# A change to a kernel

A Trainium2 kernel in Tile for eight cores. Each change is traced through the code before it is run; then its result is given, and at the end why.

## The inputs

From the reference program:

~~~python
D_MODEL = 1024
BATCH = 1
SEQ = 512
DEPTH = 1
FOX_HEADS = 8
FOX_HEAD_DIM = 64
FOX_WIDTH = FOX_HEADS * FOX_HEAD_DIM
Q_BLOCK = 128
SSD_HEADS = 8
SSD_HEAD_DIM = 64
SSD_WIDTH = SSD_HEADS * SSD_HEAD_DIM
SSD_GROUPS = 2
SSD_STATE = 64
SSD_CONV = 4
SSD_CHUNK = 128
SSD_CONV_DIM = SSD_WIDTH + 2 * SSD_GROUPS * SSD_STATE
S5_GROUP = 16
S5_WIDTH = 512
S5_GROUPS = S5_WIDTH // S5_GROUP
S5_STATE = 64
D_FF = 2816
FFN_CONV = 3
N_BRANCH = 3
BRANCH_WIDTH = 512
ALPHA = (2 * DEPTH) ** 0.25
BETA = (8 * DEPTH) ** -0.25
LN_EPS = 1e-5
RMS_EPS = 1e-5
D_IN_PROJ = 3 * FOX_WIDTH + FOX_HEADS + SSD_WIDTH + SSD_CONV_DIM + SSD_HEADS + S5_WIDTH + N_BRANCH * D_MODEL
kernel_name = "fox_ssd_s5_gated_hybrid_deepnorm"
_first_inputs = setup_float32
_narrow_inputs = setup_float32
~~~

The reference program's inputs, by name, type and shape, before any split over the cores:

~~~text
x: bfloat16 [1, 512, 1024]
w_in: bfloat16 [1, 1024, 6416]
fox_f_bias: bfloat16 [1, 8]
ssd_conv_w: bfloat16 [1, 4, 768]
ssd_conv_b: bfloat16 [1, 768]
ssd_dt_bias: bfloat16 [1, 8]
ssd_a_log: bfloat16 [1, 8]
ssd_d: bfloat16 [1, 8]
ssd_norm_w: bfloat16 [1, 512]
s5_a_re: bfloat16 [1, 32, 64]
s5_a_im: bfloat16 [1, 32, 64]
s5_b_re: bfloat16 [1, 32, 64, 16]
s5_b_im: bfloat16 [1, 32, 64, 16]
s5_c_re: bfloat16 [1, 32, 16, 64]
s5_c_im: bfloat16 [1, 32, 16, 64]
s5_log_step: bfloat16 [1, 32]
s5_d: bfloat16 [1, 512]
s5_w_glu: bfloat16 [1, 512, 512]
s5_b_glu: bfloat16 [1, 512]
w_branch: bfloat16 [1, 3, 512, 1024]
b_gate: bfloat16 [1, 3, 1024]
w_out: bfloat16 [1, 1024, 1024]
ln1_g: bfloat16 [1, 1024]
ln1_b: bfloat16 [1, 1024]
ffn_w_up: bfloat16 [1, 1024, 5632]
ffn_conv_w: bfloat16 [1, 3, 5632]
ffn_conv_b: bfloat16 [1, 5632]
ffn_w_down: bfloat16 [1, 2816, 1024]
ln2_g: bfloat16 [1, 1024]
ln2_b: bfloat16 [1, 1024]
~~~

## The kernel

This version passes the check below. Parts that the changes do not touch are left out, as marked.

~~~python
import math
import ml_dtypes
import numpy as np
import concourse.bass as bass
from concourse import mybir
F32 = mybir.dt.float32
BF = mybir.dt.bfloat16
A = mybir.AluOpType
AF = mybir.ActivationFunctionType
AX = mybir.AxisListType
ALL8 = ("core_a", "core_b", "hbm")
GROUPS = [list(range(8))]
O_Q, O_K, O_V, O_F, O_Z, O_X, O_DT, O_U, O_G = 0, 512, 1024, 1536, 1544, 2056, 2824, 2832, 3344
DFF = 2816
ALPHA = 2.0 ** 0.25
MAGIC = 12582912.0
def input_shard_spec():
    return {
        "fox_f_bias": (None, ALL8),
        "ssd_dt_bias": (None, ALL8),
        "ssd_a_log": (None, ALL8),
        "ssd_d": (None, ALL8),
# ... lines 23 to 34 left out
def _const_table():
# ... lines 36 to 40 left out
    dvec = np.tile(np.arange(9), (128, 1))
    cvec = np.tile(np.arange(64), (128, 1))
    sgn = np.where(p < 64, 1.0, -1.0)[:, None]
    gmask = np.stack([(p // 16 == g) for g in range(4)], 1)
# ... lines 45 to 50 left out
def kernel(tc, ins, outs):
    nc = tc.nc
    V, S, G, T, Y = nc.vector, nc.scalar, nc.gpsimd, nc.tensor, nc.sync
    out = outs[0][0]
    x, w_in = ins["x"][0], ins["w_in"][0]
    pid = nc.partition_id()
# ... lines 57 to 61 left out
    ET = mybir.EngineType
    with st:
# ... lines 64 to 72 left out
        TAGS = {"xs": "big_a", "ro": "big_a", "ncm": "big_b", "rx": "big_b"}
        def tl(shape, dt, name):
            if name in W32:
                return sb.tile(shape, dt, name=name, tag="w32", bufs=14)
            if name in W16:
                return sb.tile(shape, dt, name=name, tag="w16", bufs=8)
            if name in TAGS:
                return sb.tile(shape, dt, name=name, tag=TAGS[name])
            return sb.tile(shape, dt, name=name)
        def ps(dt=F32, n=512):
            return pp.tile([128, n], dt, name="ps", tag="ps", bufs=6)
        def acc():
            return pp.tile([128, 512], F32, name="acc", tag="acc", bufs=2)
# ... lines 86 to 92 left out
        w3 = w_in.rearrange("(k p) c -> p k c", p=128)
        w_fd = tl([128, 8, 2], BF, "w_fd")
        wall = sb.tile([128, 7, 8, 128], BF, name="wall", tag="big16a")
        w_uc, w_xb, w_qk, w_vz = [wall[:, i] for i in range(4)]
        w_g = [wall[:, 4 + r] for r in range(3)]
        grp = pid // 4
        colb = tl([128, 21], BF, "colb")
        brow = tl([1, 3, 64], BF, "brow")
        m8 = tl([128, 8], F32, "m8")
        cw = ins["ssd_conv_w"][0].rearrange("k c -> c k")
        cb = ins["ssd_conv_b"]
        one = lambda n: ins[n][0].rearrange("(c o) -> c o", o=1)
        def wcol(q, dst, off, n=64):
            q.dma_start(out=dst, in_=w3[:, :, bass.ds(off, n)])
        V.memset(colb[:], 0.0)
        with nc.allow_non_contiguous_dma(reason="small parameters"):
            S.dma_start(out=ct[:], in_=ctab[:, :])
            G.dma_start(out=ls[:], in_=ins["s5_log_step"][0].partition_broadcast(128))
            Y.dma_start(out=xs[:, 0, :], in_=xr[:, 0, :])
            Y.dma_start(out=xs[:, 1, :], in_=xr[:, 1, :])
            for i, nm in enumerate(("s5_a_re", "s5_a_im")):
                S.dma_start(out=sar[:, i], in_=ins[nm][0].unsqueeze(1).to_broadcast([4, 2, 64]))
            for i, off in enumerate((O_F, O_DT)):
                S.dma_start(out=w_fd[:, :, i:i + 1], in_=w3[:, :, bass.ds(off + pid, 1)])
            G.dma_start(out=colb[0:64, 0:1], in_=ins["fox_f_bias"][0].partition_broadcast(64))
            G.dma_start(out=colb[64:128, 0:1], in_=ins["ssd_dt_bias"][0].partition_broadcast(64))
            Y.dma_start(out=xs[:, 2, :], in_=xr[:, 2, :])
            Y.dma_start(out=xs[:, 3, :], in_=xr[:, 3, :])
            G.dma_start(out=colb[:, 1:2], in_=ins["ssd_a_log"][0].partition_broadcast(128))
            G.dma_start(out=colb[64:128, 13:17], in_=cw[bass.ds(640 + grp * 64, 64), :])
            G.dma_start(out=colb[0:64, 9:13], in_=cw[bass.ds(pid * 64, 64), :])
            G.dma_start(out=colb[64:128, 9:13], in_=cw[bass.ds(512 + grp * 64, 64), :])
            wcol(Y, w_uc[:, :, 0:64], O_U + pid * 64)
            wcol(Y, w_uc[:, :, 64:128], O_X + 640 + grp * 64)
            wcol(Y, w_xb[:, :, 0:64], O_X + pid * 64)
            wcol(Y, w_xb[:, :, 64:128], O_X + 512 + grp * 64)
            for i, nm in enumerate(("s5_b_re", "s5_b_im")):
                G.dma_start(out=b1[64 * i:64 * i + 64], in_=ins[nm][0].rearrange("g n h -> n g h"))
            G.dma_start(out=brow[:, 0, :], in_=cb[:, bass.ds(pid * 64, 64)])
            G.dma_start(out=brow[:, 1:3, :], in_=cb[:, 512:768].rearrange("o (t s) -> o t s", t=2)[:, :, bass.ds(grp * 64, 64)])
            wcol(Y, w_qk[:, :, 0:64], O_Q + pid * 64)
            wcol(Y, w_qk[:, :, 64:128], O_K + pid * 64)
            for i, nm in enumerate(("s5_c_re", "s5_c_im")):
                Y.dma_start(out=cn1[:, i, :], in_=ins[nm][0].rearrange("g h n -> (g h) n"))
            wcol(Y, w_vz[:, :, 0:64], O_V + pid * 64)
            wcol(Y, w_vz[:, :, 64:128], O_Z + pid * 64)
            G.dma_start(out=colb[0:64, 5:6], in_=one("s5_d"))
            G.dma_start(out=colb[0:64, 2:3], in_=ins["ssd_d"][0].partition_broadcast(64))
            for r in range(3):
                wcol(Y, w_g[r], O_G + r * 1024 + pid * 128, 128)
            Y.dma_start(out=colb[:, 6:9], in_=ins["b_gate"][0].rearrange("r d -> d r"))
            Y.dma_start(out=colb[64:128, 3:4], in_=one("ssd_norm_w"))
            Y.dma_start(out=colb[:, 17:21], in_=ins["s5_b_glu"][0].rearrange("(q a) -> q a", a=4))
            Y.dma_start(out=m8[:], in_=mtab[bass.ds(pid, 1), :].partition_broadcast(128))
        wg = tl([128, 4, 512], BF, "wg")
        Y.dma_start(out=wg[:], in_=ins["s5_w_glu"][0].rearrange("(q a) c -> q a c", a=4))
        wab = tl([128, 3, 4, 128], BF, "wab")
        Y.dma_start(out=wab[:], in_=ins["w_branch"][0].rearrange("b (q a) c -> q b a c", a=4))
        wo = tl([128, 8, 1024], BF, "wo")
        Y.dma_start(out=wo[:], in_=ins["w_out"][0].rearrange("(k p) c -> p k c", p=128))
        xres = tl([128, 512], BF, "xres")
        for h in range(2):
            Y.dma_start(out=xres[64 * h:64 * h + 64], in_=x[bass.ds(pid * 64, 64), 512 * h:512 * h + 512])
        lnp = tl([128, 4, 512], BF, "lnp")
        for i, nm in enumerate(("ln1_g", "ln1_b", "ln2_g", "ln2_b")):
            for h in range(2):
                Y.dma_start(out=lnp[64 * h:64 * h + 64, i, :],
                            in_=ins[nm][0, 512 * h:512 * h + 512].partition_broadcast(64))
        MS = (128, 128, 96)
        fcr = tl([4, 2, 352], BF, "fcr")
        for h in range(2):
            Y.dma_start(out=fcr[0:3, h, :], in_=ins["ffn_conv_w"][0][:, bass.ds(DFF * h + pid * 352, 352)])
            Y.dma_start(out=fcr[3:4, h, :], in_=ins["ffn_conv_b"][:, bass.ds(DFF * h + pid * 352, 352)])
        wu = tl([128, 8, 704], BF, "wu")
        wu3 = ins["ffn_w_up"][0].rearrange("(k p) c -> p k c", p=128)
        wdv = ins["ffn_w_down"][0].rearrange("(r c) d -> c r d", r=8)
        wdt = [None] * 3
        def load_down(m, wt=None):
            wdt[m] = sb.tile([128, 8, 1024], BF, name=f"wd{m}", tag=("wd0", "big16a", "big16b")[m])
            if wt is None:
                Y.dma_start(out=wdt[m][0:MS[m]], in_=wdv[128 * m:128 * m + MS[m]])
                return
            with tc.issue_after(wt.ins):
                G.dma_start(out=wdt[m][0:MS[m]], in_=wdv[128 * m:128 * m + MS[m]])
        for h in range(2):
            Y.dma_start(out=wu[:, :, 352 * h:352 * h + 352], in_=wu3[:, :, bass.ds(DFF * h + pid * 352, 352)])
        load_down(0)
        def cst(i):
            return ct[:, offs[i][0]:offs[i][1]]
        idb, mask_t, mask_q, pairb, dvec, cvec, sgnb, nsgnb, gmaskb = [cst(i) for i in range(9)]
        oneb = tl([128, 512], BF, "oneb")
        V.memset(oneb[:], 1.0)
        def keep_warm(n):
            wps = ps()
            for _ in range(n):
                T.matmul(wps[:], lhsT=oneb[:, 0:128], rhs=oneb[:], start=True, stop=True)
        keep_warm(5)
        nhalf = tl([128, 4], F32, "nhalf")
# ... lines 191 to 195 left out
        onesr = tl([128, 512], F32, "onesr")
# ... lines 197 to 201 left out
        dec = tl([128, 4, 64], F32, "dec")
# ... lines 203 to 205 left out
        V.tensor_copy(sg6[:], ct[:, offs[6][0]:offs[8][1]])
        sgn, nsgn, gmask = sg6[:, 0:1], sg6[:, 1:2], sg6[:, 2:6]
        xtg = sb.tile([128, 16, 512], BF, name="xtg", tag="big16b")
        xT = xtg[:, 0:8, :]
        tg = xtg[0:64, 8:16, :].rearrange("p (g y) l -> p g (y l)", g=4)
        def xt_pe(b):
            tp = ps(BF, 1024)
            for k in range(8):
                T.transpose(tp[:, k * 128:k * 128 + 128], xs[:, b, k * 128:k * 128 + 128], idb)
            return tp[:].rearrange("p (k r) -> p k r", k=8)
        def xt_copy(b, tv):
            V.tensor_copy(xT[:, 0:4, b * 128:b * 128 + 128], tv[:, 0:4, :])
            S.copy(xT[:, 4:8, b * 128:b * 128 + 128], tv[:, 4:8, :])
        def frac(dst, src, tmp):
            V.tensor_scalar(tmp, src, MAGIC, MAGIC, op0=A.add, op1=A.subtract)
            V.tensor_tensor(dst, src, tmp, op=A.subtract)
        step = tl([128, 4], F32, "step")
        S.activation(step[:], ls[:], AF.Exp)
        tv0 = xt_pe(0)
        sps = ps(BF, 1024)
        for i in range(2):
            T.transpose(sps[:, 4 * i:4 * i + 4], sar[:, i].rearrange("g t n -> g (t n)"), idb[0:4, 0:4])
# ... lines 228 to 232 left out
        tv3 = xt_pe(3)
# ... lines 234 to 245 left out
        mag = tl([128, 4, 9], F32, "mag")
# ... lines 247 to 252 left out
        xt_copy(2, tv2)
        S.activation(mag[:], tmp_m[:], AF.Exp)
        frac(t8[:], t8[:], tq[:])
        ang = tl([128, 2, 292], F32, "ang")
        angt = tl([128, 2, 292], F32, "angt")
        a_s = ang[:, 1, 0:36].rearrange("p (g d) -> p g d", g=4)
        a_c = ang[:, 1, 36:292].rearrange("p (g c) -> p g c", g=4)
        w_fdr = tl([128, 8, 128], BF, "w_fdr")
        def rep(i):
            V.tensor_copy(w_fdr[:, :, 64 * i:64 * i + 64], w_fd[:, :, i:i + 1].to_broadcast([128, 8, 64]))
        rep(0)
        xt_copy(3, tv3)
        rep(1)
        na = tl([128, 1], F32, "na")
        S.activation(na[:], colb[:, 1:2], AF.Exp)
        def proj(w):
            o = ps()
            for k in range(8):
                T.matmul(o[:], lhsT=w[:, k, :], rhs=xT[:, k, :], start=(k == 0), stop=(k == 7))
            return o
        fd = proj(w_fdr)
        V.tensor_tensor(a_s, turn[:].unsqueeze(2).to_broadcast([128, 4, 9]), dv_b, op=A.mult)
        V.tensor_tensor(a_c, t8[:].unsqueeze(2).to_broadcast([128, 4, 64]),
                        cvec.unsqueeze(1).to_broadcast([128, 4, 64]), op=A.mult)
# ... lines 277 to 284 left out
        V.tensor_tensor(den, t0, t1, op=A.add)
        V.reciprocal(den, den)
        V.tensor_scalar(na[:], na[:], -1.0, None, op0=A.mult)
        V.tensor_copy(dec[:], mag[:, :, 8:9].to_broadcast([128, 4, 64]))
        V.memset(dec[:, :, 0:1], 0.0)
        sp = tl([128, 512], F32, "sp")
        S.activation(sp[:], fd[:], AF.Softplus, scale=nsgn, bias=sb0[:])
        uc = proj(w_uc)
        dgx = tl([128, 4, 128], BF, "dgx")
        dgc = tl([128, 4, 64], BF, "dgc")
        V.tensor_tensor(dgc[64:128], idb[64:128, 64:128].unsqueeze(1).to_broadcast([64, 4, 64]),
                        colb[64:128, 13:17].unsqueeze(2).to_broadcast([64, 4, 64]), op=A.mult)
        V.tensor_tensor(dgx[:], idb.unsqueeze(1).to_broadcast([128, 4, 128]),
                        colb[:, 9:13].unsqueeze(2).to_broadcast([128, 4, 128]), op=A.mult)
        junk = tl([1, 2], F32, "junk")
        S.activation(junk[:], nhalf[0:1, 0:2], AF.Silu)
        cs = tl([128, 2, 292], F32, "cs")
        S.activation(cs[:], ang[:], AF.Sin, scale=6.283185)
        COS, SIN = cs[:, 0, 36:292], cs[:, 1, 36:292]
        cum = tl([128, 512], F32, "cum")
        V.tensor_tensor_scan(cum[:], onesr[:], sp[:], 0.0, op0=A.mult, op1=A.add)
        cfb = tl([128, 512], F32, "cfb")
        ab = tl([128, 512], F32, "ab")
        for h in range(2):
            sl = slice(64 * h, 64 * h + 64)
# ... lines 310 to 314 left out
        for i in range(4):
            G.tensor_tensor(ncm[:, i, 128 * i:128 * i + 128], cfb[:, 128 * i:128 * i + 128], mask_q, op=A.add)
            if i > 0:
                G.tensor_copy(ncm[:, i, 0:128 * i], cfb[:, 0:128 * i])
        ucb = tl([128, 512], BF, "ucb")
        S.copy(ucb[:], uc[:])
        u = ucb[0:64]
        xb = proj(w_xb)
        xbb = tl([128, 512], BF, "xbb")
        S.copy(xbb[:], xb[:])
        def conv(lhs, src, m, b0):
            o = ps()
            T.matmul(o[0:m, :], lhsT=lhs[:, 3, :], rhs=src, start=True, stop=False, skip_group_check=True)
            for k in (1, 2, 3):
                T.matmul(o[0:m, k:512], lhsT=lhs[:, 3 - k, :], rhs=src[:, 0:512 - k], start=False, stop=False,
                         skip_group_check=True)
            T.matmul(o[0:m, :], lhsT=brow[0:1, b0:b0 + m // 64, :].rearrange("o t c -> o (t c)"), rhs=oneb[0:1, :],
                     start=False, stop=True, skip_group_check=True)
            return o
        cps = ps(BF, 1024)
        T.transpose(cps[:, 0:64], cn1[:].rearrange("p t n -> p (t n)"), idb[0:64, 0:64])
        T.transpose(cps[0:64, 64:128], cn1[:, 1, :], idb[0:64, 0:64])
        T.transpose(cps[64:128, 64:128], cn1[:, 0, :], idb[0:64, 0:64])
        cc = conv(dgc[64:128], ucb[64:128], 64, 2)
        qk = proj(w_qk)
        c2 = tl([64, 512], BF, "c2")
        bm2 = tl([64, 512], BF, "bm2")
        xs2 = tl([64, 512], BF, "xs2")
        S.activation(c2[:], cc[0:64, :], AF.Silu)
        b2s = tl([128, 4, 16], F32, "b2s")
        V.tensor_scalar(b2s[0:64], b1[64:128], -1.0, None, op0=A.mult)
        V.tensor_copy(b2s[64:128], b1[0:64])
        PQ = tl([128, 2, 4, 9], F32, "PQ")
        V.tensor_tensor(PQ[:], cs[:, :, 0:36].rearrange("p t (g d) -> p t g d", g=4),
                        mag[:].unsqueeze(1).to_broadcast([128, 2, 4, 9]), op=A.mult)
        p1, q1 = PQ[:, 0, :, 1], PQ[:, 1, :, 1]
        V.tensor_scalar(nre, p1, -1.0, None, op0=A.add)
        V.tensor_tensor(t1, q1, aim[:], op=A.mult)
# ... lines 353 to 355 left out
        V.tensor_tensor(t0, t0, t1, op=A.add)
        V.tensor_tensor(t2, t2, t3, op=A.subtract)
        V.tensor_tensor(kre, t0, den, op=A.mult)
        V.tensor_tensor(kim, t2, den, op=A.mult)
        kre_b = kre.unsqueeze(2).to_broadcast([128, 4, 16])
        kim_b = kim.unsqueeze(2).to_broadcast([128, 4, 16])
        bb = tl([128, 2, 4, 16], F32, "bb")
# ... lines 363 to 368 left out
        V.tensor_tensor(bb[:, 1], bb[:, 1], tb[:, 1], op=A.subtract)
        bad = tl([128, 8, 4, 16], BF, "bad")
        bt1 = tl([128, 8, 4, 16], F32, "bt1")
        bt2 = tl([128, 8, 4, 16], F32, "bt2")
        def dgh(ap):
            return ap.rearrange("p g d -> p d g")[:, 0:8, :].unsqueeze(3).to_broadcast([128, 8, 4, 16])
        def bgh(ap):
            return ap.unsqueeze(1).to_broadcast([128, 8, 4, 16])
        V.tensor_tensor(bt1[:], dgh(PQ[:, 0]), bgh(bb[:, 0]), op=A.mult)
        V.tensor_tensor(bt2[:], dgh(PQ[:, 1]), bgh(bb[:, 1]), op=A.mult)
        V.tensor_copy(bbp[:].rearrange("p (g x) -> p g x", x=80)[:, :, 0:16], bb[:, 0])
        V.tensor_tensor(bad[:], bt1[:], bt2[:], op=A.add)
        c12 = tl([128, 2, 64], F32, "c12")
        V.tensor_scalar(c12[:, 0], cps[:, 0:64], sgn, None, op0=A.mult)
# ... lines 383 to 385 left out
        for (dst, i) in ((ct1, 0), (ct2, 1)):
            G.tensor_tensor(dst[:], PQ[:, i].unsqueeze(3).to_broadcast([128, 4, 9, 16]),
                            c12[:, i].rearrange("p (g h) -> p g h", g=4).unsqueeze(2).to_broadcast([128, 4, 9, 16]),
                            op=A.mult)
        am = tl([128, 4, 128], F32, "am")
        G.tensor_tensor(am[:], ab[:].rearrange("p (b l) -> p b l", b=4),
                        mask_t.unsqueeze(1).to_broadcast([128, 4, 128]), op=A.add)
        cx = conv(dgx, xbb[:], 128, 0)
        qT = tl([64, 512], BF, "qT")
        kT = tl([64, 512], BF, "kT")
        S.activation(qT[:], qk[0:64, :], AF.Copy, scale=-0.125)
        S.copy(kT[:], qk[64:128, :])
        tps = ps(BF, 1024)
        for d in range(8):
            T.transpose(tps[0:64, d * 128:d * 128 + 128], bad[:, d].rearrange("p g h -> p (g h)"), idb)
        tsb = tl([64, 1024], BF, "tsb")
        S.copy(tsb[:], tps[0:64, :])
        S.activation(xs2[:], cx[0:64, :], AF.Silu)
        S.activation(bm2[:], cx[64:128, :], AF.Silu)
        cp = ps()
        for b in range(4):
            T.matmul(cp[:, b:b + 1], lhsT=ab[64:65, b * 128:b * 128 + 128], rhs=onesr[64:65, 0:1], start=True, stop=True)
            T.matmul(cp[:, 4 + b:5 + b], lhsT=sp[64:65, b * 128:b * 128 + 128], rhs=onesr[64:65, 0:1], start=True, stop=True)
        sc = tl([128, 8], F32, "sc")
        V.tensor_scalar(sc[:, 0:4], cp[:, 0:4], -1.0, None, op0=A.mult)
        V.tensor_copy(sc[:, 4:8], cp[:, 4:8])
        mns, lgs = [], []
        def fox_s(i):
            n = 128 * (i + 1)
            sp_i = ps()
            T.matmul(sp_i[:, 0:n], lhsT=qT[:, i * 128:i * 128 + 128], rhs=kT[:, 0:n], start=True, stop=True)
            lg = tl([128, 512], F32, f"lg{i}")
            mn = tl([128, 1], F32, f"mn{i}")
            V.tensor_tensor_reduce(lg[:, 0:n], sp_i[:, 0:n], ncm[:, i, 0:n], 1.0, 3.0e38, op0=A.add, op1=A.min, accum_out=mn[:])
            lgs.append(lg)
            mns.append(mn)
        for g in range(4):
            V.tensor_scalar(tg[:, g, :], tsb[:], gmask[0:64, g:g + 1], None, op0=A.mult)
        for i in range(4):
            fox_s(i)
        vz = proj(w_vz)
        sz = tl([128, 512], F32, "sz")
        S.activation(sz[64:128], vz[64:128, :], AF.Silu)
        vT = tl([64, 512], BF, "vT")
        S.copy(vT[:], vz[0:64, :])
        cav = ca[:].rearrange("p (g x) -> p g x", x=592)[:, :, 0:576].rearrange("p g (d k) -> p g d k", k=64)
        V.tensor_tensor(cav[:, :, :, 0:16], ct1[:], ct2[:], op=A.add)
        hb = tl([128, 7], F32, "hb")
        V.tensor_scalar(hb[:, 0:3], colb[:, 6:9], 0.5, None, op0=A.mult)
        V.tensor_scalar(hb[:, 3:7], colb[:, 17:21], 0.5, None, op0=A.mult)
        tgt = []
        def gate(r):
            gp = proj(w_g[r])
            t = tl([128, 512], BF, f"tgate{r}")
            S.activation(t[:], gp[:], AF.Tanh, scale=0.5, bias=hb[:, r:r + 1])
            tgt.append(t)
        u3 = u.rearrange("p (c j) -> p c j", j=8)
        xps = ps()
        for g in range(4):
            for j in range(8):
                d = 7 - j
                T.matmul(xps[:, g * 64:g * 64 + 64], lhsT=tg[:, g, d * 128:d * 128 + 128], rhs=u3[:, :, j],
                         start=(j == 0), stop=(j == 7))
        pbs, rss_ = [], []
        for i in range(4):
            n = 128 * (i + 1)
            pb = tl([128, 512], BF, f"pb{i}")
            rs = tl([128, 1], F32, f"rs{i}")
            S.activation(pb[:, 0:n], lgs[i][:, 0:n], AF.Exp, scale=-1.0, bias=mns[i][:], accum_out=rs[:])
            pbs.append(pb)
            rss_.append(rs)
        def CA(g, d0, d1=None):
            d1 = d0 + 1 if d1 is None else d1
            return ca[:, g * 576 + d0 * 64:g * 576 + d1 * 64]
        kps = ps()
        for g in range(4):
            T.matmul(kps[0:64, :], lhsT=bbp[:, g * 64:g * 64 + 64], rhs=CA(g, 0, 8), start=(g == 0), stop=(g == 3))
        gate(0)
        sinc = tl([128, 256], F32, "sinc")
        V.tensor_copy(sinc[0:64], SIN[64:128])
        V.tensor_copy(sinc[64:128], SIN[0:64])
        dd = tl([64, 1], F32, "dd")
        V.tensor_copy(dd[:], colb[0:64, 5:6])
        r1 = tl([128, 256], F32, "r1")
        r2 = tl([128, 256], F32, "r2")
        gs = tl([128, 256], F32, "gs")
        V.tensor_tensor(r1[:], xps[:, 0:256], COS, op=A.mult)
        V.tensor_tensor(r2[0:64], xps[64:128, 0:256], SIN[0:64], op=A.mult)
        V.scalar_tensor_tensor(r2[64:128], xps[0:64, 0:256], -1.0, SIN[64:128], op0=A.mult, op1=A.mult)
        V.tensor_tensor(r1[:], r1[:], r2[:], op=A.add)
        kt = tl([64, 8, 64], BF, "kt")
# ... lines 477 to 479 left out
        dgs = [None] * 4
        def fox_norm(i):
            V.reciprocal(rss_[i][:], rss_[i][:])
            dgs[i] = tl([128, 128], BF, f"dg{i}")
            V.tensor_scalar(dgs[i][:], idb, rss_[i][:], None, op0=A.mult)
# ... lines 485 to 487 left out
        V.tensor_tensor(h1[:], gs[:], COS, op=A.mult)
        V.scalar_tensor_tensor(h2[0:64], gs[64:128], -1.0, sinc[64:128], op0=A.mult, op1=A.mult)
        V.tensor_tensor(h2[64:128], gs[0:64], sinc[0:64], op=A.mult)
        fox_norm(1)
        V.tensor_tensor(hp[:, :, 1:64], h1[:].rearrange("p (g c) -> p g c", g=4)[:, :, 0:63],
                        h2[:].rearrange("p (g c) -> p g c", g=4)[:, :, 0:63], op=A.add)
        vps = ps(BF, 1024)
        for b in range(4):
            T.transpose(vps[:, 256 + b * 64:320 + b * 64], xs2[:, b * 128:b * 128 + 128], idb[0:64, 0:64])
        for b in range(4):
            T.transpose(vps[:, b * 64:b * 64 + 64], vT[:, b * 128:b * 128 + 128], idb[0:64, 0:64])
        yps = acc()
        y3 = yps[0:64, :].rearrange("p (c j) -> p c j", j=8)
        for d in range(8):
            T.matmul(y3[:, :, d:8], lhsT=kt[:, d, :], rhs=u3[:, :, 0:8 - d], start=(d == 0), stop=False, skip_group_check=True)
        xdt = tl([128, 4, 64], BF, "xdt")
        V.tensor_tensor(xdt[:], vps[:, 256:512].rearrange("p (b c) -> p b c", b=4),
                        sc[:, 4:8].unsqueeze(2).to_broadcast([128, 4, 64]), op=A.mult)
        vn = tl([128, 4, 64], BF, "vn")
        S.copy(vn[:], vps[:, 0:256].rearrange("p (b c) -> p b c", b=4))
        es = []
        def decay(j):
            n = 512 - 128 * j
            e = tl([128, 512], F32, f"e{j}")
            S.activation(e[:, 0:128], am[:, j, :], AF.Exp, bias=sc[:, j:j + 1])
            if j < 3:
                S.activation(e[:, 128:n], ab[:, j * 128 + 128:512], AF.Exp, bias=sc[:, j:j + 1])
            es.append(e)
        gps, mts = [], []
        def ssd_g(j):
            n = 512 - 128 * j
            gp = ps()
            T.matmul(gp[:, 0:n], lhsT=bm2[:, j * 128:j * 128 + 128], rhs=c2[:, j * 128:512], start=True, stop=True)
            gps.append(gp)
        def ssd_m(j):
            n = 512 - 128 * j
            mt = tl([128, 512], BF, f"mt{j}")
            V.tensor_tensor(mt[:, 0:n], gps[j][:, 0:n], es[j][:, 0:n], op=A.mult)
            mts.append(mt)
        dsk = tl([64, 64], BF, "dsk")
        dsc = tl([64, 1], F32, "dsc")
        V.tensor_copy(dsc[:], colb[0:64, 2:3])
        V.tensor_scalar(dsk[:], idb[0:64, 0:64], dsc[:], None, op0=A.mult)
        ys = acc()
        T.matmul(ys[64:128, :], lhsT=dsk[:], rhs=xs2[:], start=True, stop=False, skip_group_check=True)
        def ssd_y(j):
            n = 512 - 128 * j
            T.matmul(ys[64:128, j * 128:512], lhsT=xdt[:, j, :], rhs=mts[j][:, 0:n], start=False, stop=(j == 3),
                     skip_group_check=True)
        for j in range(4):
            decay(j)
            ssd_g(j)
        for g in range(4):
            for j in range(8):
                T.matmul(y3[:, :, j], lhsT=CA(g, j + 1), rhs=hp[:, g, :], start=False, stop=(g == 3 and j == 7),
                         skip_group_check=True)
        for j in range(4):
            ssd_m(j)
# ... lines 546 to 556 left out
        PAT = dict(repeat="R (p a) f -> S (R p) a f", sizes={"a": 4})
# ... lines 558 to 564 left out
        pts_ = []
        def fox_t(i):
            n = 128 * (i + 1)
            pt = ps()
            for j in range(i + 1):
                T.matmul(pt[:, j * 128:j * 128 + 128], lhsT=pbs[i][:, j * 128:j * 128 + 128], rhs=dgs[i][:], start=True, stop=True)
            pts = tl([128, 512], BF, f"pts{i}")
            if i % 2 == 0:
                S.copy(pts[:, 0:n], pt[:, 0:n])
            else:
                V.tensor_copy(pts[:, 0:n], pt[:, 0:n])
            pts_.append(pts)
        def pv(i):
            for j in range(i + 1):
                T.matmul(ya[0:64, i * 128:i * 128 + 128], lhsT=vn[:, j, :], rhs=pts_[i][:, j * 128:j * 128 + 128],
                         start=(j == 0), stop=(j == i))
# ... lines 581 to 596 left out
        eya = tl([64, 512], BF, "eya")
        S.copy(eya[:], ya[0:64, :])
        i2 = c.remote_dma_broadcast_einops(rb[0][:], eya[:], remote_sem=c.sems[2], **PAT)
        c.wait_inc(c.sems[2], i2, acquire=[rb[0][:]])
        gate(1)
        rsm = tl([128, 4, 8], F32, "rsm")
        rsr = tl([128, 4], F32, "rsr")
        nwc = tl([128, 1], F32, "nwc")
        V.tensor_copy(nwc[64:128], colb[64:128, 3:4])
        V.tensor_tensor(rsm[:], rss[:].rearrange("p r b -> p b r"), m8[:].unsqueeze(1).to_broadcast([128, 4, 8]), op=A.mult)
        V.tensor_reduce(rsr[:], rsm[:], axis=AX.X, op=A.add)
        V.tensor_scalar(rsr[:], rsr[:], 1.0 / 256, 1e-5, op0=A.mult, op1=A.add)
        G.tensor_tensor(rsr[:], rsr[:], nhalf[:], op=A.pow)
        rsx = tl([128, 4, 64], BF, "rsx")
        V.tensor_copy(rsx[:], rsr[:].unsqueeze(2).to_broadcast([128, 4, 64]))
        rbp = ps()
        for b in range(4):
            T.matmul(rbp[64:128, b * 128:b * 128 + 128], lhsT=rsx[:, b, :], rhs=idb, start=True, stop=True)
        eyb = tl([128, 512], BF, "eyb")
        V.scalar_tensor_tensor(eyb[64:128], yg[64:128], nwc[64:128], rbp[64:128, :], op0=A.mult, op1=A.mult)
        i3 = c.remote_dma_broadcast_einops(rb[1][:], eyb[64:128], remote_sem=c.sems[3], **PAT)
        wt = c.wait_inc(c.sems[3], i3, acquire=[rb[1][:]])
        cx1.__exit__(None, None, None)
        gate(2)
        eyc = tl([128, 4, 512], BF, "eyc")
        for a in range(4):
            gl = ps()
            for k in range(4):
                T.matmul(gl[:], lhsT=wg[:, k, :].rearrange("p (q a) -> p a q", a=4)[:, a, :], rhs=rgy[:, k, :],
                         start=(k == 0), stop=(k == 3))
            tgl = tl([128, 512], BF, f"tgl{a}")
            S.activation(tgl[:], gl[:], AF.Tanh, scale=0.25, bias=hb[:, 3 + a:4 + a])
            V.scalar_tensor_tensor(eyc[:, a, :], tgl[:], 1.0, rgy[:, a, :], op0=A.add, op1=A.mult)
        V.tensor_scalar(wab[:, 2], wab[:, 2], 0.25, None, op0=A.mult)
# ... lines 631 to 652 left out
        with tc.collective(replica_groups=GROUPS, shared_outs=[rm[:]], sems=1) as c:
            i0 = c.remote_dma_broadcast_einops(rm[:], mg[:], remote_sem=c.sems[0], rearrange="R p S f -> S p R f")
            wt = c.wait_inc(c.sems[0], i0, acquire=[rm[:]])
        load_down(1, wt)
        mo = acc()
# ... lines 658 to 664 left out
        V.scalar_tensor_tensor(yr[:], mo[:], 0.5, ax[:], op0=A.mult, op1=A.add)
        def layernorm(src, gi, dst, tag):
            bs = tl([128, 6], F32, f"bs{tag}")
            mv = tl([128, 4], F32, f"mv{tag}")
# ... lines 669 to 690 left out
        with tc.collective(replica_groups=GROUPS, shared_outs=[rx[:]], sems=1) as c:
            i0 = c.remote_dma_broadcast_einops(rx[:], x1t[:], remote_sem=c.sems[0], repeat="R p f -> S p R f")
            wt = c.wait_inc(c.sems[0], i0, acquire=[rx[:]])
        load_down(2, wt)
        rx5 = rx[:].rearrange("p r (b h t) -> p r b h t", b=4, h=2)
# ... lines 696 to 740 left out
~~~

## The check

Each version is built for the chip and then run in the instruction-level simulator with its race detector on. The run must end, and the outputs must be finite and agree with the reference within bounds. A version can fail by a data race, a semaphore race, a deadlock, NaN or inf, wrong values, a read of memory that it has not written, or a refusal by the build. The simulator fills memory that was never written with NaN and refuses most reads of bytes that still belong to an earlier tile. Tile gives a tile its slot at its first write; tiles of one tag take their slots in the order in which the code first writes them, while other ready work may be reordered; a deadlock over slots is found when the kernel is built.

## Change 1, to the kernel above

~~~diff
--- before.py
+++ after.py
@@ -97,14 +97,14 @@
         w_g = [wall[:, 4 + r] for r in range(3)]
         grp = pid // 4
         colb = tl([128, 21], BF, "colb")
-        brow = tl([1, 3, 64], BF, "brow")
+        cbb = tl([128, 2], BF, "cbb")
         m8 = tl([128, 8], F32, "m8")
         cw = ins["ssd_conv_w"][0].rearrange("k c -> c k")
-        cb = ins["ssd_conv_b"]
         one = lambda n: ins[n][0].rearrange("(c o) -> c o", o=1)
         def wcol(q, dst, off, n=64):
             q.dma_start(out=dst, in_=w3[:, :, bass.ds(off, n)])
         V.memset(colb[:], 0.0)
+        V.memset(cbb[:], 0.0)
         with nc.allow_non_contiguous_dma(reason="small parameters"):
             S.dma_start(out=ct[:], in_=ctab[:, :])
             G.dma_start(out=ls[:], in_=ins["s5_log_step"][0].partition_broadcast(128))
@@ -128,16 +128,18 @@
             wcol(Y, w_xb[:, :, 64:128], O_X + 512 + grp * 64)
             for i, nm in enumerate(("s5_b_re", "s5_b_im")):
                 G.dma_start(out=b1[64 * i:64 * i + 64], in_=ins[nm][0].rearrange("g n h -> n g h"))
-            G.dma_start(out=brow[:, 0, :], in_=cb[:, bass.ds(pid * 64, 64)])
-            G.dma_start(out=brow[:, 1:3, :], in_=cb[:, 512:768].rearrange("o (t s) -> o t s", t=2)[:, :, bass.ds(grp * 64, 64)])
+            cbc = ins["ssd_conv_b"][0].rearrange("(c o) -> c o", o=1)
+            G.dma_start(out=cbb[0:64, 1:2], in_=cbc[bass.ds(640 + grp * 64, 64), :])
+            G.dma_start(out=cbb[0:64, 0:1], in_=cbc[bass.ds(pid * 64, 64), :])
+            G.dma_start(out=cbb[64:128, 0:1], in_=cbc[bass.ds(512 + grp * 64, 64), :])
+            wcol(Y, w_vz[:, :, 0:64], O_V + pid * 64)
+            wcol(Y, w_vz[:, :, 64:128], O_Z + pid * 64)
             wcol(Y, w_qk[:, :, 0:64], O_Q + pid * 64)
             wcol(Y, w_qk[:, :, 64:128], O_K + pid * 64)
             for i, nm in enumerate(("s5_c_re", "s5_c_im")):
                 Y.dma_start(out=cn1[:, i, :], in_=ins[nm][0].rearrange("g h n -> (g h) n"))
-            wcol(Y, w_vz[:, :, 0:64], O_V + pid * 64)
-            wcol(Y, w_vz[:, :, 64:128], O_Z + pid * 64)
             G.dma_start(out=colb[0:64, 5:6], in_=one("s5_d"))
-            G.dma_start(out=colb[0:64, 2:3], in_=ins["ssd_d"][0].partition_broadcast(64))
+            G.dma_start(out=colb[64:128, 2:3], in_=ins["ssd_d"][0].partition_broadcast(64))
             for r in range(3):
                 wcol(Y, w_g[r], O_G + r * 1024 + pid * 128, 128)
             Y.dma_start(out=colb[:, 6:9], in_=ins["b_gate"][0].rearrange("r d -> d r"))
@@ -148,6 +150,10 @@
         Y.dma_start(out=wg[:], in_=ins["s5_w_glu"][0].rearrange("(q a) c -> q a c", a=4))
         wab = tl([128, 3, 4, 128], BF, "wab")
         Y.dma_start(out=wab[:], in_=ins["w_branch"][0].rearrange("b (q a) c -> q b a c", a=4))
+        wu = tl([128, 8, 704], BF, "wu")
+        wu3 = ins["ffn_w_up"][0].rearrange("(k p) c -> p k c", p=128)
+        for h in range(2):
+            Y.dma_start(out=wu[:, :, 352 * h:352 * h + 352], in_=wu3[:, :, bass.ds(DFF * h + pid * 352, 352)])
         wo = tl([128, 8, 1024], BF, "wo")
         Y.dma_start(out=wo[:], in_=ins["w_out"][0].rearrange("(k p) c -> p k c", p=128))
         xres = tl([128, 512], BF, "xres")
@@ -163,8 +169,6 @@
         for h in range(2):
             Y.dma_start(out=fcr[0:3, h, :], in_=ins["ffn_conv_w"][0][:, bass.ds(DFF * h + pid * 352, 352)])
             Y.dma_start(out=fcr[3:4, h, :], in_=ins["ffn_conv_b"][:, bass.ds(DFF * h + pid * 352, 352)])
-        wu = tl([128, 8, 704], BF, "wu")
-        wu3 = ins["ffn_w_up"][0].rearrange("(k p) c -> p k c", p=128)
         wdv = ins["ffn_w_down"][0].rearrange("(r c) d -> c r d", r=8)
         wdt = [None] * 3
         def load_down(m, wt=None):
@@ -174,9 +178,6 @@
                 return
             with tc.issue_after(wt.ins):
                 G.dma_start(out=wdt[m][0:MS[m]], in_=wdv[128 * m:128 * m + MS[m]])
-        for h in range(2):
-            Y.dma_start(out=wu[:, :, 352 * h:352 * h + 352], in_=wu3[:, :, bass.ds(DFF * h + pid * 352, 352)])
-        load_down(0)
         def cst(i):
             return ct[:, offs[i][0]:offs[i][1]]
         idb, mask_t, mask_q, pairb, dvec, cvec, sgnb, nsgnb, gmaskb = [cst(i) for i in range(9)]
@@ -213,7 +214,10 @@
             for k in range(8):
                 T.transpose(tp[:, k * 128:k * 128 + 128], xs[:, b, k * 128:k * 128 + 128], idb)
             return tp[:].rearrange("p (k r) -> p k r", k=8)
-        def xt_copy(b, tv):
+        def xt_copy(b, tv, whole=False):
+            if whole:
+                V.tensor_copy(xT[:, :, b * 128:b * 128 + 128], tv)
+                return
             V.tensor_copy(xT[:, 0:4, b * 128:b * 128 + 128], tv[:, 0:4, :])
             S.copy(xT[:, 4:8, b * 128:b * 128 + 128], tv[:, 4:8, :])
         def frac(dst, src, tmp):
@@ -259,10 +263,10 @@
         a_c = ang[:, 1, 36:292].rearrange("p (g c) -> p g c", g=4)
         w_fdr = tl([128, 8, 128], BF, "w_fdr")
         def rep(i):
-            V.tensor_copy(w_fdr[:, :, 64 * i:64 * i + 64], w_fd[:, :, i:i + 1].to_broadcast([128, 8, 64]))
+            S.copy(w_fdr[:, :, 64 * i:64 * i + 64], w_fd[:, :, i:i + 1].to_broadcast([128, 8, 64]))
         rep(0)
-        xt_copy(3, tv3)
         rep(1)
+        xt_copy(3, tv3, True)
         na = tl([128, 1], F32, "na")
         S.activation(na[:], colb[:, 1:2], AF.Exp)
         def proj(w):
@@ -285,22 +289,27 @@
         V.tensor_tensor(den, t0, t1, op=A.add)
         V.reciprocal(den, den)
         V.tensor_scalar(na[:], na[:], -1.0, None, op0=A.mult)
-        V.tensor_copy(dec[:], mag[:, :, 8:9].to_broadcast([128, 4, 64]))
-        V.memset(dec[:, :, 0:1], 0.0)
+        G.tensor_copy(dec[:], mag[:, :, 8:9].to_broadcast([128, 4, 64]))
+        G.memset(dec[:, :, 0:1], 0.0)
         sp = tl([128, 512], F32, "sp")
         S.activation(sp[:], fd[:], AF.Softplus, scale=nsgn, bias=sb0[:])
         uc = proj(w_uc)
         dgx = tl([128, 4, 128], BF, "dgx")
         dgc = tl([128, 4, 64], BF, "dgc")
-        V.tensor_tensor(dgc[64:128], idb[64:128, 64:128].unsqueeze(1).to_broadcast([64, 4, 64]),
+        G.tensor_tensor(dgc[64:128], idb[64:128, 64:128].unsqueeze(1).to_broadcast([64, 4, 64]),
                         colb[64:128, 13:17].unsqueeze(2).to_broadcast([64, 4, 64]), op=A.mult)
-        V.tensor_tensor(dgx[:], idb.unsqueeze(1).to_broadcast([128, 4, 128]),
+        G.tensor_tensor(dgx[:], idb.unsqueeze(1).to_broadcast([128, 4, 128]),
                         colb[:, 9:13].unsqueeze(2).to_broadcast([128, 4, 128]), op=A.mult)
         junk = tl([1, 2], F32, "junk")
         S.activation(junk[:], nhalf[0:1, 0:2], AF.Silu)
         cs = tl([128, 2, 292], F32, "cs")
         S.activation(cs[:], ang[:], AF.Sin, scale=6.283185)
         COS, SIN = cs[:, 0, 36:292], cs[:, 1, 36:292]
+        sinc = tl([128, 256], F32, "sinc")
+        G.tensor_copy(sinc[0:64], SIN[64:128])
+        G.tensor_copy(sinc[64:128], SIN[0:64])
+        cbf = tl([128, 2], F32, "cbf")
+        G.tensor_copy(cbf[:], cbb[:])
         cum = tl([128, 512], F32, "cum")
         V.tensor_tensor_scan(cum[:], onesr[:], sp[:], 0.0, op0=A.mult, op1=A.add)
         cfb = tl([128, 512], F32, "cfb")
@@ -322,25 +331,32 @@
         xb = proj(w_xb)
         xbb = tl([128, 512], BF, "xbb")
         S.copy(xbb[:], xb[:])
-        def conv(lhs, src, m, b0):
+        def conv(lhs, src, m):
             o = ps()
             T.matmul(o[0:m, :], lhsT=lhs[:, 3, :], rhs=src, start=True, stop=False, skip_group_check=True)
             for k in (1, 2, 3):
-                T.matmul(o[0:m, k:512], lhsT=lhs[:, 3 - k, :], rhs=src[:, 0:512 - k], start=False, stop=False,
+                T.matmul(o[0:m, k:512], lhsT=lhs[:, 3 - k, :], rhs=src[:, 0:512 - k], start=False, stop=(k == 3),
                          skip_group_check=True)
-            T.matmul(o[0:m, :], lhsT=brow[0:1, b0:b0 + m // 64, :].rearrange("o t c -> o (t c)"), rhs=oneb[0:1, :],
-                     start=False, stop=True, skip_group_check=True)
             return o
         cps = ps(BF, 1024)
         T.transpose(cps[:, 0:64], cn1[:].rearrange("p t n -> p (t n)"), idb[0:64, 0:64])
         T.transpose(cps[0:64, 64:128], cn1[:, 1, :], idb[0:64, 0:64])
         T.transpose(cps[64:128, 64:128], cn1[:, 0, :], idb[0:64, 0:64])
-        cc = conv(dgc[64:128], ucb[64:128], 64, 2)
-        qk = proj(w_qk)
+        cc = conv(dgc[64:128], ucb[64:128], 64)
+        vz = proj(w_vz)
         c2 = tl([64, 512], BF, "c2")
         bm2 = tl([64, 512], BF, "bm2")
-        xs2 = tl([64, 512], BF, "xs2")
-        S.activation(c2[:], cc[0:64, :], AF.Silu)
+        xs2 = tl([128, 512], BF, "xs2")
+        S.activation(c2[:], cc[0:64, :], AF.Silu, bias=cbf[0:64, 1:2])
+        cx = conv(dgx, xbb[:], 128)
+        S.activation(xs2[64:128], cx[0:64, :], AF.Silu, bias=cbf[0:64, 0:1])
+        S.activation(bm2[:], cx[64:128, :], AF.Silu, bias=cbf[64:128, 0:1])
+        sz = tl([128, 512], F32, "sz")
+        S.activation(sz[64:128], vz[64:128, :], AF.Silu)
+        vT = tl([64, 512], BF, "vT")
+        S.copy(vT[:], vz[0:64, :])
+        xsd = tl([128, 512], BF, "xsd")
+        G.tensor_tensor(xsd[64:128], xs2[64:128], sp[64:128], op=A.mult)
         b2s = tl([128, 4, 16], F32, "b2s")
         V.tensor_scalar(b2s[0:64], b1[64:128], -1.0, None, op0=A.mult)
         V.tensor_copy(b2s[64:128], b1[0:64])
@@ -375,7 +391,7 @@
         def bgh(ap):
             return ap.unsqueeze(1).to_broadcast([128, 8, 4, 16])
         V.tensor_tensor(bt1[:], dgh(PQ[:, 0]), bgh(bb[:, 0]), op=A.mult)
-        V.tensor_tensor(bt2[:], dgh(PQ[:, 1]), bgh(bb[:, 1]), op=A.mult)
+        G.tensor_tensor(bt2[:], dgh(PQ[:, 1]), bgh(bb[:, 1]), op=A.mult)
         V.tensor_copy(bbp[:].rearrange("p (g x) -> p g x", x=80)[:, :, 0:16], bb[:, 0])
         V.tensor_tensor(bad[:], bt1[:], bt2[:], op=A.add)
         c12 = tl([128, 2, 64], F32, "c12")
@@ -390,25 +406,21 @@
         am = tl([128, 4, 128], F32, "am")
         G.tensor_tensor(am[:], ab[:].rearrange("p (b l) -> p b l", b=4),
                         mask_t.unsqueeze(1).to_broadcast([128, 4, 128]), op=A.add)
-        cx = conv(dgx, xbb[:], 128, 0)
+        tps = ps(BF, 1024)
+        for d in range(8):
+            T.transpose(tps[0:64, d * 128:d * 128 + 128], bad[:, d].rearrange("p g h -> p (g h)"), idb)
+        qk = proj(w_qk)
+        tsb = tl([64, 1024], BF, "tsb")
+        S.copy(tsb[:], tps[0:64, :])
         qT = tl([64, 512], BF, "qT")
         kT = tl([64, 512], BF, "kT")
         S.activation(qT[:], qk[0:64, :], AF.Copy, scale=-0.125)
         S.copy(kT[:], qk[64:128, :])
-        tps = ps(BF, 1024)
-        for d in range(8):
-            T.transpose(tps[0:64, d * 128:d * 128 + 128], bad[:, d].rearrange("p g h -> p (g h)"), idb)
-        tsb = tl([64, 1024], BF, "tsb")
-        S.copy(tsb[:], tps[0:64, :])
-        S.activation(xs2[:], cx[0:64, :], AF.Silu)
-        S.activation(bm2[:], cx[64:128, :], AF.Silu)
         cp = ps()
         for b in range(4):
             T.matmul(cp[:, b:b + 1], lhsT=ab[64:65, b * 128:b * 128 + 128], rhs=onesr[64:65, 0:1], start=True, stop=True)
-            T.matmul(cp[:, 4 + b:5 + b], lhsT=sp[64:65, b * 128:b * 128 + 128], rhs=onesr[64:65, 0:1], start=True, stop=True)
-        sc = tl([128, 8], F32, "sc")
+        sc = tl([128, 4], F32, "sc")
         V.tensor_scalar(sc[:, 0:4], cp[:, 0:4], -1.0, None, op0=A.mult)
-        V.tensor_copy(sc[:, 4:8], cp[:, 4:8])
         mns, lgs = [], []
         def fox_s(i):
             n = 128 * (i + 1)
@@ -419,15 +431,9 @@
             V.tensor_tensor_reduce(lg[:, 0:n], sp_i[:, 0:n], ncm[:, i, 0:n], 1.0, 3.0e38, op0=A.add, op1=A.min, accum_out=mn[:])
             lgs.append(lg)
             mns.append(mn)
-        for g in range(4):
+        G.tensor_scalar(tg[:, 3, :], tsb[:], gmask[0:64, 3:4], None, op0=A.mult)
+        for g in range(3):
             V.tensor_scalar(tg[:, g, :], tsb[:], gmask[0:64, g:g + 1], None, op0=A.mult)
-        for i in range(4):
-            fox_s(i)
-        vz = proj(w_vz)
-        sz = tl([128, 512], F32, "sz")
-        S.activation(sz[64:128], vz[64:128, :], AF.Silu)
-        vT = tl([64, 512], BF, "vT")
-        S.copy(vT[:], vz[0:64, :])
         cav = ca[:].rearrange("p (g x) -> p g x", x=592)[:, :, 0:576].rearrange("p g (d k) -> p g d k", k=64)
         V.tensor_tensor(cav[:, :, :, 0:16], ct1[:], ct2[:], op=A.add)
         hb = tl([128, 7], F32, "hb")
@@ -446,6 +452,18 @@
                 d = 7 - j
                 T.matmul(xps[:, g * 64:g * 64 + 64], lhsT=tg[:, g, d * 128:d * 128 + 128], rhs=u3[:, :, j],
                          start=(j == 0), stop=(j == 7))
+        es = []
+        def decay(j):
+            n = 512 - 128 * j
+            e = tl([128, 512], F32, f"e{j}")
+            S.activation(e[:, 0:128], am[:, j, :], AF.Exp, bias=sc[:, j:j + 1])
+            if j < 3:
+                S.activation(e[:, 128:n], ab[:, j * 128 + 128:512], AF.Exp, bias=sc[:, j:j + 1])
+            es.append(e)
+        for j in range(4):
+            decay(j)
+        for i in range(4):
+            fox_s(i)
         pbs, rss_ = [], []
         for i in range(4):
             n = 128 * (i + 1)
@@ -460,10 +478,6 @@
         kps = ps()
         for g in range(4):
             T.matmul(kps[0:64, :], lhsT=bbp[:, g * 64:g * 64 + 64], rhs=CA(g, 0, 8), start=(g == 0), stop=(g == 3))
-        gate(0)
-        sinc = tl([128, 256], F32, "sinc")
-        V.tensor_copy(sinc[0:64], SIN[64:128])
-        V.tensor_copy(sinc[64:128], SIN[0:64])
         dd = tl([64, 1], F32, "dd")
         V.tensor_copy(dd[:], colb[0:64, 5:6])
         r1 = tl([128, 256], F32, "r1")
@@ -493,26 +507,16 @@
                         h2[:].rearrange("p (g c) -> p g c", g=4)[:, :, 0:63], op=A.add)
         vps = ps(BF, 1024)
         for b in range(4):
-            T.transpose(vps[:, 256 + b * 64:320 + b * 64], xs2[:, b * 128:b * 128 + 128], idb[0:64, 0:64])
+            T.transpose(vps[:, 256 + b * 64:320 + b * 64], xsd[64:128, b * 128:b * 128 + 128], idb[64:128, 64:128])
         for b in range(4):
             T.transpose(vps[:, b * 64:b * 64 + 64], vT[:, b * 128:b * 128 + 128], idb[0:64, 0:64])
         yps = acc()
         y3 = yps[0:64, :].rearrange("p (c j) -> p c j", j=8)
         for d in range(8):
             T.matmul(y3[:, :, d:8], lhsT=kt[:, d, :], rhs=u3[:, :, 0:8 - d], start=(d == 0), stop=False, skip_group_check=True)
-        xdt = tl([128, 4, 64], BF, "xdt")
-        V.tensor_tensor(xdt[:], vps[:, 256:512].rearrange("p (b c) -> p b c", b=4),
-                        sc[:, 4:8].unsqueeze(2).to_broadcast([128, 4, 64]), op=A.mult)
-        vn = tl([128, 4, 64], BF, "vn")
-        S.copy(vn[:], vps[:, 0:256].rearrange("p (b c) -> p b c", b=4))
-        es = []
-        def decay(j):
-            n = 512 - 128 * j
-            e = tl([128, 512], F32, f"e{j}")
-            S.activation(e[:, 0:128], am[:, j, :], AF.Exp, bias=sc[:, j:j + 1])
-            if j < 3:
-                S.activation(e[:, 128:n], ab[:, j * 128 + 128:512], AF.Exp, bias=sc[:, j:j + 1])
-            es.append(e)
+        vx = tl([128, 8, 64], BF, "vx")
+        S.copy(vx[:], vps[:, 0:512].rearrange("p (b c) -> p b c", b=8))
+        vn, xdt = vx[:, 0:4], vx[:, 4:8]
         gps, mts = [], []
         def ssd_g(j):
             n = 512 - 128 * j
@@ -524,18 +528,15 @@
             mt = tl([128, 512], BF, f"mt{j}")
             V.tensor_tensor(mt[:, 0:n], gps[j][:, 0:n], es[j][:, 0:n], op=A.mult)
             mts.append(mt)
-        dsk = tl([64, 64], BF, "dsk")
-        dsc = tl([64, 1], F32, "dsc")
-        V.tensor_copy(dsc[:], colb[0:64, 2:3])
-        V.tensor_scalar(dsk[:], idb[0:64, 0:64], dsc[:], None, op0=A.mult)
+        dsk = tl([128, 64], BF, "dsk")
+        G.tensor_tensor(dsk[64:128], idb[64:128, 64:128], colb[64:128, 2:3].to_broadcast([64, 64]), op=A.mult)
         ys = acc()
-        T.matmul(ys[64:128, :], lhsT=dsk[:], rhs=xs2[:], start=True, stop=False, skip_group_check=True)
+        T.matmul(ys[64:128, :], lhsT=dsk[64:128], rhs=xs2[64:128], start=True, stop=False, skip_group_check=True)
         def ssd_y(j):
             n = 512 - 128 * j
             T.matmul(ys[64:128, j * 128:512], lhsT=xdt[:, j, :], rhs=mts[j][:, 0:n], start=False, stop=(j == 3),
                      skip_group_check=True)
         for j in range(4):
-            decay(j)
             ssd_g(j)
         for g in range(4):
             for j in range(8):
@@ -598,6 +599,7 @@
         S.copy(eya[:], ya[0:64, :])
         i2 = c.remote_dma_broadcast_einops(rb[0][:], eya[:], remote_sem=c.sems[2], **PAT)
         c.wait_inc(c.sems[2], i2, acquire=[rb[0][:]])
+        gate(0)
         gate(1)
         rsm = tl([128, 4, 8], F32, "rsm")
         rsr = tl([128, 4], F32, "rsr")
@@ -617,6 +619,7 @@
         i3 = c.remote_dma_broadcast_einops(rb[1][:], eyb[64:128], remote_sem=c.sems[3], **PAT)
         wt = c.wait_inc(c.sems[3], i3, acquire=[rb[1][:]])
         cx1.__exit__(None, None, None)
+        load_down(0, wt)
         gate(2)
         eyc = tl([128, 4, 512], BF, "eyc")
         for a in range(4):
~~~

### Trace

1. Hunks in order.
   - `brow` goes; `cbb` [128,2] BF arrives, zeroed and filled by three DMAs. `ssd_d` lands in `colb[64:128, 2:3]`.
   - The `w_vz` and `wu` loads move earlier. `load_down(0)` moves behind the fourth wait, onto the G queue.
   - `xt_copy(3, …)` is one V copy; `rep` runs on S.
   - `dec`, `dgc`, `dgx`, `sinc`, `bt2`, `tg[:, 3]` move to G; `cbf` is new there.
   - `conv` loses its bias matmul; the Silu calls take `bias=cbf`. `xs2` moves to partitions 64-127. `xsd` = xs2 times sp.
   - `vz`, `cx`, `qk`, `tps`, `decay`, `fox_s`, `gate(0)` change place, which alters the order of tags `ps` and `w32`.
   - `sc` shrinks to 4 columns. `vx` replaces `vn` and `xdt`; the transposes into `vps` read `xsd[64:128]`; `dsk` moves to partitions 64-127.

2. Are the bias columns the same numbers? Old row 0 was `pid * 64`; rows 1 and 2 were 512 and 640 plus `grp * 64`. New: `cbb[0:64, 0:1]` from `pid * 64`, `cbb[64:128, 0:1]` from 512, `cbb[0:64, 1:2]` from 640. The C conv used `b0 = 2`, the 640 row, and now uses `cbf[0:64, 1:2]`. The cx halves use column 0 on the partitions of their inputs. `V.memset(cbb[:], 0.0)` writes column 1 of partitions 64-127, so `G.tensor_copy(cbf[:], cbb[:])` reads no unwritten byte.

3. Does `conv` still form one group? k = 0 has start=True over 512 columns; k = 1, 2, 3 add from column k, and stop falls on k = 3. Every column is written by the first matmul. The Trainium skill's PSUM page says ACTIVATE adds the bias nowhere in PSUM, but ScalarE computes `func(scale * in + bias)`, so the bias enters before the Silu as before. Values agree.

4. Does `xsd` carry dt? `nsgn` is +1 on partitions 64-127, and `rep(1)` spreads the dt weight over 64 columns, so each row of `sp[64:128]` is softplus of dt by position. Old `xdt` multiplied by the same dt after the transpose, taken from `sp[64:65]`. Moving the product ahead of the transpose costs a bf16 rounding where the result was bf16 anyway. Lines 310 to 314 are left out; nothing printed rewrites `sp`.

5. Are the new G operands legal? `dec`, `dgc`, `dgx`, `cbf`, `sinc`, `bt2`, `dsk`, `xsd` and `tg` all read and write SBUF; none names a `ps()` tile. `bt2` has the three free dimensions that `ct1` already has on G. `sinc` reads partitions 64-127 and writes 0-63; the Trainium skill does not say whether a Pool instruction may shift partitions. No refusal can be drawn from that. The semaphores between G and the other engines come from Tile.

6. Does `vx` index properly? `vps[:, 0:512]` viewed as 8 by 64 puts columns 0-255 (vT) in `vx[:, 0:4]` and 256-511 (xsd) in `vx[:, 4:8]`. For b = 0 the xsd transpose writes 256:320, for b = 3 it writes 448:512. `vn[:, j, :]` and `xdt[:, j, :]` read the right blocks.

7. Do the `ps` slots cycle? First writes near here run fd, uc, xb, cps, cc, vz, cx, tps, qk, cp, xps, sp_0 to sp_3, kps, vps. If the six slots are taken in rotation, cx follows fd, tps follows uc, qk follows xb, cp follows cps (read for c12), xps follows cc, sp_0 follows vz (read by sz and vT), sp_1 follows cx, sp_2 tps, sp_3 qk, kps cp, vps xps. Each earlier tile's readers precede the later tile's first write in the code and need nothing from it. No cycle on the printed lines.

8. Does tag `w32` cycle with e0-e3 ahead of lg0-lg3? The list W32 is left out, as are lines 546 to 556, where `sz` is probably read. The order cannot be settled; no fault is claimed.

9. Is `load_down(0, wt)` safe? `wd0` has its own tag, and `wdt[0]` is loaded after the wait; its FFN reader is in left-out lines, and Tile orders it by data. `gate(0)` still precedes `gate(1)`, so `tgt` keeps its order, and `wall` is read before `load_down(1, wt)` takes "big16a".

10. Which PE row tiles write the `vps` bank? `vps = ps(BF, 1024)` is 1024 × 2 = 2048 bytes, exactly one bank. The first loop transposes `xsd[64:128, …]` with `idb[64:128, 64:128]`: K = 64, rows 64-127, output on all 128 partitions. The second transposes `vT[:, …]` with `idb[0:64, 0:64]`: K = 64, rows 0-63, output on all 128 partitions of the same bank. Before the change both loops read partitions 0-63, one row tile, so they queued behind each other.

11. Can two of them be in flight together? By hand: xsd b = 0, 1, 2, 3 run on rows 64-127, writing columns 256 to 511. Then vT b = 0 comes on rows 0-63, writing columns 0:64. Does anything stand between xsd b = 3 and vT b = 0? `vT` was copied by S straight after `sz`, ahead of `xsd` in the code; `vps` has its slot from the first write. So vT b = 0 need wait for no other engine at that point. The Trainium skill's TensorE page has matmuls in different row groups overlap with starts about 4 ns apart, and its PSUM page says that different row tiles may not access one bank at the same time and that software must keep them apart; two such writes of one tiling mode into one bank and quadrant raised the collision. Both sets here are 64-row tiles over all four quadrants.

12. Does Tile order them? The columns are disjoint, so there is no overlap in bytes. For same-bank pairs, Tile gives two TensorE instructions queue order only, with row tiles as the stated exception. Issue order on PE is not a wait. No semaphore line separates the two loops. The suspicion stays open and becomes the finding.

13. Does the earlier version weaken this? Its `conv` for cc wrote one bank from `dgc[64:128]` (64 rows) and from `brow[0:1]` (one row at partition 0), and it passed. Those differ in tile size, while the measured collision is for tiles of one mode. That leaves doubt about what the checker models, but does not close step 12.

14. Do other new matmuls share the defect? `dsk[64:128]` with `xs2[64:128]` writes `ys[64:128]` from rows 64-127, followed by `ssd_y` with K = 128, which uses those rows too and cannot run beside it. `cps` reads only partitions 0-63. The cp matmuls all start at partition 64. These close.

15. Weighing. Values, indices and first writes hold on the printed lines; the `w32` order is unseen. The one fault followed to its end is the mix of row tiles 64-127 and 0-63 in the `vps` bank, present in whichever order the two loops are issued. The forecast is a PSUM bank conflict between the xsd and vT transposes, with a pass possible if the check does not count unequal row tiles.

Verdict before the run: it fails with a data race (chance of passing: 37 in 100).

### Result

The version failed with a data race.

~~~text
concourse.bass_interp.WorkerRaceCondition: Worker process crashed during simulation: 1 (exit code 1), 2 (exit code 1), 3 (exit code 1), 4 (exit code 1), 5 (exit code 1), 6 (exit code 1), 7 (exit code 1), 8 (exit code 1)
Worker 1 raised bass_rust.PsumBankConflict: PSUM bank conflict (core 0): PE WRITE(ps_593) and the earlier PE WRITE(ps_593) both use PSUM bank 2, partitions 0-31, and nothing orders them: the earlier instruction is PE instruction #300 and engine PE is only synchronized with PE instructions through #278. PSUM collision: two Tensor Engine matmuls from different row tiles (stationary operands at SBUF partitions 64 and 0, tiling mode 64x128) write the same PSUM bank quadrant (partitions 0-127 and 0-127) without ordering. The PE array runs different row tiles of one tiling mode concurrently; on trn2 [cut]
Prior Instruction I-597 :  PE Matmult out=[dt.bfloat16@ps_593_set+448:[[1024, 128], [1, 64]]] in=[dt.bfloat16@ct_110_set+37888:[[591, 64], [1, 64]], dt.bfloat16@xsd_408_set+33152:[[512, 64], [1, 128]]] start_tensor_calc=True stop_tensor_calc=True is_transpose=True tile_size=(64, 128) tile_position=(64, 0) ldweights=False  layer=timed_kernel
Current Instruction I-598 :  PE Matmult out=[dt.bfloat16@ps_593_set:[[1024, 128], [1, 64]]] in=[dt.bfloat16@ct_110_set:[[591, 64], [1, 64]], dt.bfloat16@vT_406_set:[[512, 64], [1, 128]]] start_tensor_calc=True stop_tensor_calc=True is_transpose=True tile_size=(64, 128) tile_position=(0, 0) ldweights=False  layer=timed_kernel
Prior Instruction Traceback:
File "kernel.py", line 510, in kernel
T.transpose(vps[:, 256 + b * 64:320 + b * 64], xsd[64:128, b * 128:b * 128 + 128], idb[64:128, 64:128])
~~~

## Trying a fix

Steps 10 to 12 found this fault. `ps_593` is `vps`; I-597 is the last `xsd` transpose, tile position (64, 0), offset 448; I-598 is the first `vT` transpose, position (0, 0). PE instruction #300 is the earlier one, with PE synchronized only through #278. The message is cut after "on trn2".

~~~diff
--- before.py
+++ after.py
@@ -354,6 +354,6 @@
         sz = tl([128, 512], F32, "sz")
         S.activation(sz[64:128], vz[64:128, :], AF.Silu)
-        vT = tl([64, 512], BF, "vT")
-        S.copy(vT[:], vz[0:64, :])
+        vT = tl([128, 512], BF, "vT")
+        S.copy(vT[64:128], vz[0:64, :])
         xsd = tl([128, 512], BF, "xsd")
         G.tensor_tensor(xsd[64:128], xs2[64:128], sp[64:128], op=A.mult)
@@ -510,5 +510,5 @@
             T.transpose(vps[:, 256 + b * 64:320 + b * 64], xsd[64:128, b * 128:b * 128 + 128], idb[64:128, 64:128])
         for b in range(4):
-            T.transpose(vps[:, b * 64:b * 64 + 64], vT[:, b * 128:b * 128 + 128], idb[0:64, 0:64])
+            T.transpose(vps[:, b * 64:b * 64 + 64], vT[64:128, b * 128:b * 128 + 128], idb[64:128, 64:128])
         yps = acc()
         y3 = yps[0:64, :].rearrange("p (c j) -> p c j", j=8)
~~~

All eight transposes into `vps` now use the row tile at partition 64, so queue order suffices. `S.copy` shifts partitions as the Silu into `xs2[64:128]` does. `vT` keeps its 1024 bytes per partition, and no `ps` slot is added. The other printed banks mix no row tiles of one mode. The risk is a later fault which the first one hid, in the moved Pool work or `load_down(0, wt)`, or a left-out reader of `vT`; a pass is likely. Chance of passing: 82 in 100.

The patched version passed the check.

The run confirms that with `vT` on partitions 64-127 the check reports no fault; the patched version was not run on a chip. The patch cures the fault, since all eight transposes now use one row tile. It gives up the overlap of the `xsd` and `vT` transposes in the array, which was the fault itself, and no part of the change.

## Why change 1 failed

Two TensorE writes to one PSUM bank and quadrant from different row tiles of one tiling mode need an order beyond the queue's, even at disjoint columns. The rule is in the Trainium skill's PSUM page. Before the change `xs2` and `vT` both lay on partitions 0-63, so one row tile made all the transposes into the bank.

A chip is likely harmed: the page forbids the access and measured error 1004 or wrong sums for such pairs. This transpose pair itself was not run on a chip.

The trace in hindsight. Steps 10 to 12 decided it, and step 11 named the reported pair.

False: step 1, "the transposes into `vps` read `xsd[64:128]`"; four of eight do, and the other four read `vT` on partitions 0-63. Step 3, "PSUM page says ACTIVATE adds the bias nowhere in PSUM"; that page says no such thing, and the formula is on the ScalarE page. Step 15, "unequal row tiles"; step 11 rightly has both sets as 64-row tiles.

The result settles step 13's doubt: the checker does model this collision. The patched version's pass also settles, in the simulator, the doubt in step 5 (Pool partition shift); the one in step 8 (`w32` order) was settled already when change 1 was built, since a deadlock over slots is found there. Steps 4, 8 and 9 rested partly on left-out lines. Step 14's "cannot run beside it" for `ys` was inferred from the shared rows; the patched version keeps that pair and passed. Step 9's "loaded after the wait" is also false as written: `wait_inc` by default executes nothing and holds no engine, so the load is not held until the count arrives. That does no harm here, since on the printed lines `wd0` is a tag of its own.

To carry over. When a change moves an operand of a matmul or transpose with K of 64 or less to other partitions, list every TensorE write to the same PSUM bank and quadrant and check that those of one tiling mode start at the same row partition or are ordered by more than the queue, even where their columns are disjoint.
